# A change to a kernel

A Trainium2 kernel in raw Bass. Each change is traced through the code before it is run; then its result is given, and at the end why.

## The inputs

From the reference program:

~~~python
D_MODEL = 1024
BATCH = 1
SEQ = 512
DEPTH = 2
DEC_BATCH = 8
DEC_SEQ = 4
PAST_LEN = 4096
PAGE_SIZE = 128
N_MIXERS = 2
N_MLA_LAYERS = (DEPTH + 1) // 2
N_SWA_LAYERS = DEPTH // 2
RMS_EPS = 1e-6
ROPE_THETA = 10000.0
Q_BLOCK = 128
MLA_HEADS = 8
Q_LORA = 384
KV_LORA = 256
QK_NOPE = 128
QK_ROPE = 64
V_HEAD = 128
MLA_ROW = KV_LORA + QK_ROPE
MLA_SCALE = 1.0 / math.sqrt(QK_NOPE + QK_ROPE)
SWA_HEADS = 16
SWA_KV_HEADS = 4
SWA_GROUP = SWA_HEADS // SWA_KV_HEADS
SWA_HEAD_DIM = 64
WINDOW = 128
SWA_SCALE = 1.0 / math.sqrt(SWA_HEAD_DIM)
N_GROUPS = 4
EXPERTS_PER_GROUP = 8
N_EXPERTS = N_GROUPS * EXPERTS_PER_GROUP
TOP_K_IN_GROUP = 2
D_FF_EXPERT = 512
MOE_BLOCK = 128
kernel_name = 'hybrid_mla_swa_hmoe_step'
~~~

The reference program's inputs, by name, type and shape:

~~~text
x_prompt: float32 [1, 512, 1024]
x_sample: float32 [8, 4, 1024]
cache_mla: float32 [1, 320, 128, 320]
cache_swa_kv: float32 [1, 8, 128, 2, 4, 64]
page_table: int32 [8, 32]
norm_mix: float32 [2, 1024]
norm_ffn: float32 [2, 1024]
norm_final: float32 [1024]
mla_w_a: float32 [1, 1024, 704]
mla_q_norm: float32 [1, 384]
mla_wq_b: float32 [1, 384, 1536]
mla_kv_norm: float32 [1, 256]
mla_wkv_b: float32 [1, 256, 2048]
mla_wo: float32 [1, 1024, 1024]
swa_wqkv: float32 [1, 1024, 1536]
swa_bqkv: float32 [1, 1536]
swa_sinks: float32 [1, 16]
swa_wo: float32 [1, 1024, 1024]
swa_bo: float32 [1, 1024]
moe_w_group: float32 [2, 1024, 4]
moe_b_group: float32 [2, 4]
moe_w_expert: float32 [2, 1024, 32]
moe_b_expert: float32 [2, 32]
moe_w_gate: float32 [2, 32, 1024, 512]
moe_w_up: float32 [2, 32, 1024, 512]
moe_w_down: float32 [2, 32, 512, 1024]
~~~

## The kernel

This version passes the check below. Parts that the changes do not touch are left out, as marked.

~~~python
from contextlib import ExitStack
import concourse.bass as bass
from concourse import mybir
F32 = mybir.dt.float32
I32 = mybir.dt.int32
U32 = mybir.dt.uint32
ALU = mybir.AluOpType
ACT = mybir.ActivationFunctionType
X = mybir.AxisListType.X
XY = mybir.AxisListType.XY
P = 128
D = 1024
KD = D // P
SEQ, NB, NT = 512, 8, 4
NS = NB * NT
PT = SEQ // P
TILES = PT + 1
TOK = SEQ + NS
QL, CL, DR = 384, 256, 64
ROW = CL + DR
H, DN = 8, 128
PAIRS = H // 2
PAGES = 32
HALF, QUARTER = PAGES // 2, PAGES // 4
PARTS = 2 * NB
PHYS = 320
MLA_SCALE = 1.0 / (DN + DR) ** 0.5
UNITS = H * PT
PIECES, BY_ACT, BY_DVE = 9, 4, 5
AT_STEP = ((0, 1), (2,), (3,), (4,), (5,), (6,), (7,), (8,))
SH, SKV, SD = 16, 4, 64
SG = SH // SKV
SUNITS = SH // 2
WIN = 128
SWA_SCALE = 1.0 / SD ** 0.5
QKV = (SH + 2 * SKV) * SD
NE, NG, EG = 32, 4, 8
FF = 512
KF = FF // P
BLK = 64
MORE = (TOK + BLK - 1) // BLK - 1
LIST = 2 * TOK // BLK + 1
FAR = 4096.0
EPS = 1e-6
NEG = -1e30
AHEAD = 2
LOOK = 3
FETCHES = NE
EARLY = 2
INTO = (EARLY, FETCHES // 2)
MADE = NE // 2 - EARLY
SAVES = ((TILES + 1) // 2, TILES // 2)
STORES = NE // 2 + 1
DMA = 16
SUMS_SWA = (TILES, TILES + 1)
ROOT_MOE = (0, 7)
# ... lines 57 to 63 stand in the diff
OUT_MM = (("wo_mm", TILES + 1), ("wlong_mm", 23))
LAST_FIRST = (0, 1, 2, PT, PT - 1)
EVENTS = {
    "pool": "moe_done z_clear bo_added",
    "vector": """x_pad meansq h_ready hTb a_ms rows_ready cT_ready kv_dve qr_ready
        nm_ready o_m_ready wuk_dve qlat_ready nms_ready
        olat_ready oTs_ready wo_added lg_ready gsub_ready esub_ready sel_ready nb_ready
        list_ready lst_ready onehot_ready idx_ready hid_ready hidT_ready y1_ready y_added diag_ready
        keysT_ready qrep_dve y_ready zs_ready zp_ready zo_ready""",
    "scalar": """sumsq_ready root_ready hTa a_sq a_root cqT_ready q_act kv_act p_ready pT_m_ready oT_act
        wuk_act p_s_ready o_s_ready gexp_ready eexp_ready silu_ready y0_ready xeT_ready
        qrep_act pT_s_ready pTn_ready zpT_act""",
    "tensor": """hT_mm a_mm rowsT_mm q_mm swap_mm s_mm pT_mm o_mm oT_mm wuk_mm qlat_mm
        qk_mm new_mm pv_mm oc_mm oTs_mm wo_mm lg_mm rank_mm pre_mm
        listrow_mm idx_mm gu_mm ht_mm d_mm xt_mm
        qrep_mm pT_s_mm pTn_mm""",
}
LATER = {
    "wlong_ev": ("nm_ready", UNITS),
    "qkr_ready": ("kv_dve", BY_DVE * PAIRS),
    "wk_ev": ("qr_ready", PAIRS),
    "wscore_ev": ("pT_m_ready", UNITS),
    "wp_norm": ("o_m_ready", UNITS),
    "kb_dve": ("olat_ready", 1),
    "zpT_dve": ("nms_ready", PARTS + 1),
    "wq_ev": ("q_act", BY_ACT * PAIRS),
    "wexp": ("p_ready", UNITS),
    "wpT_ev": ("oT_act", H),
    "woT_ev": ("kv_act", 0),
    "kb_act": ("wuk_act", 3),
    "zexp": ("p_s_ready", PARTS + 1),
    "wlong_mm": ("s_mm", UNITS),
    "wk_mm": ("q_mm", PIECES * PAIRS),
    "wq_mm": ("swap_mm", 0),
    "wscore_mm": ("pT_mm", UNITS),
    "wpT_mm": ("o_mm", UNITS),
    "wpv_mm": ("oT_mm", 0),
    "kb_mm": ("wuk_mm", 4),
    "z_mm": ("new_mm", 1),
    "sum_mm": ("s_mm", UNITS + 23),
    "page_mm": ("a_mm", TILES),
    "direct_ready": ("a_ms", TILES),
    "first_mm": ("rowsT_mm", TILES),
    "first_act": ("cqT_ready", TILES),
    "first_dve": ("cT_ready", TILES),
    "third_pages0": ("w_a_in", 1),
# ... lines 110 to 115 stand in the diff
        mlaconst_in swaconst_in""",
    "sync": """x_first_in x_in w_a_in w_a_late_in wqp_in wkp_in pages0 pages1 wkvb_in wo_in rows_out gu0_in gu1_in gu2_in
        d0_in d1_in d2_in wqkv_in wo_w_in y_out0 y_out1 state_out windows_out cacheb_in ptab_in rw_in
        ybuf0 ybuf1 ybuf2""",
}
POOLS = TRANSFERS["pool"].split()
MORE_EVENTS = """more_marks more_idx_mm more_idx_cv more_xt_mm more_xeT more_gu_mm more_silu more_hid more_ht_mm
    more_hidT more_d_mm more_y0 more_y1 more_done"""
MORE_TRANSFERS = "more_weights more_gather0 more_gather1 more_scatter0 more_scatter1"
def slot_of(e):
    return (2 - e) % SLOTS
def cols(start, size):
    return slice(start, start + size) if isinstance(start, int) else bass.ds(start, size)
def rows_of(T):
    return NS if isinstance(T, int) and T == PT else P
class Arena:
    def __init__(self, mem, start, end):
        self.mem, self.at, self.end = mem, start, end
    def take(self, *shape, dt=F32):
        n = 1
        for size in shape:
            n *= size
        v = self.mem[:, self.at:self.at + n]
        self.at += n
        assert self.at <= self.end, (self.at, self.end)
        if dt is not F32:
            v = v.bitcast(dt)
        if len(shape) == 2:
            v = v.rearrange("p (a b) -> p a b", a=shape[0])
        elif len(shape) == 3:
            v = v.rearrange("p (a b c) -> p a b c", a=shape[0], b=shape[1])
        elif len(shape) == 4:
            v = v.rearrange("p (a b c d) -> p a b c d", a=shape[0], b=shape[1], c=shape[2])
        return v
def build(nc, a, o):
    with ExitStack() as ctx:
        WORDS = 53200
        mem = ctx.enter_context(nc.sbuf_tensor("mem", [P, WORDS], F32))
        ps = ctx.enter_context(nc.psum_tensor("ps", [P, 8, 512], F32))
        sig = {}
        for names in (*EVENTS.values(), *TRANSFERS.values()):
            for name in names.split():
                sig[name] = ctx.enter_context(nc.semaphore(name))
        for name in (MORE_EVENTS + " " + MORE_TRANSFERS).split():
            sig[name] = ctx.enter_context(nc.semaphore(name))
        sig["passed"] = ctx.enter_context(nc.semaphore("passed"))
        for name, (base, _) in LATER.items():
            sig[name] = sig[base]
        def happened(name, k):
            return k + AHEAD + (LATER[name][1] if name in LATER else 0)
        def landed(name, k):
            base, before = LATER.get(name, (name, 0))
            return (k + before if base in POOLS else k + before + AHEAD) * DMA
        def turnstile(eng):
            eng.sem_inc(sig["passed"], 1)
        def start_more(eng, L, names):
            if L:
                for name in names.split():
                    eng.sem_clear(sig["more_" + name])
        def start_counts(eng, which):
            for name in EVENTS.get(which, "").split():
                eng.sem_inc(sig[name], AHEAD)
            for name in TRANSFERS["sync"].split() if which == "sync" else ():
                eng.sem_inc(sig[name], AHEAD * DMA)
        keep = Arena(mem, 0, WORDS)
        x = keep.take(TILES * D)
        ident = keep.take(P)
        before = keep.take(P)
        ones = keep.take(P)
        slots = keep.take(BLK)
        idx = keep.take(NE)
        idxm = keep.take(NE)
        blkat = keep.take(MORE)
        epart = keep.take(1)
        tokcode = keep.take(2, TILES)
# ... lines 191 to 210 left out
        wgt = [[mem[:, at + n * KD * FF:at + (n + 1) * KD * FF] for n in range(3)] for at in slot_at]
# ... lines 212 to 237 left out
        qrS = m.take(PAIRS, NS)
# ... lines 239 to 299 left out
        hidT = r.take(KF, BLK)
# ... lines 301 to 370 left out
        rows_in = nc.dram_tensor("moe_rows_in", (TOK, D), F32, kind="Internal").ap()
        rows_back = nc.dram_tensor("moe_rows_back", (2 * TOK, D), F32, kind="Internal").ap()
# ... lines 373 to 385 left out
        def _(sp):
# ... lines 387 to 389 left out
            sp.dma_start(w_a[:, 0:KD // 2], w_a_src[:, 0:KD // 2]).then_inc(sig["w_a_in"], DMA)
            sp.dma_start(w_a[:, KD // 2:], w_a_src[:, KD // 2:]).then_inc(sig["w_a_late_in"], DMA)
            sp.dma_start(x[:, D:PT * D].rearrange("p (t d) -> p t d", t=PT - 1),
                         a["x_prompt"][0, P:].rearrange("(t p) d -> p t d", p=P)).then_inc(sig["x_in"], DMA)
            sp.wait_ge(sig["x_pad"], happened("x_pad", 1))
            sp.dma_start(xt(PT, NS), a["x_sample"].rearrange("b t d -> (b t) d")).then_inc(sig["x_in"], DMA)
            sp.dma_start(ptab[0:1, :], a["page_table"].rearrange("b n -> (b n)").unsqueeze(0)
                         ).then_inc(sig["ptab_in"], DMA)
            wq = a["mla_wq_b"][0].rearrange("(k p) n -> p k n", p=P)
            wkv = a["mla_wkv_b"][0].rearrange("(k p) n -> p k n", p=P)
            def rows_out(T):
                sp.wait_ge(sig["rows_ready"], happened("rows_ready", T + 1))
                n = rows_of(T)
                dst = (o["mla_rows_sample"][0].rearrange("b t c -> (b t) c") if n == NS
                       else o["mla_rows_prompt"][0, 0][cols(T * P, P), :])
                sp.dma_start(dst, rowbuf[0:n, :]).then_inc(sig["rows_out"], DMA)
            def load_pages(b):
                mine = [16 * i + j for i in range(2) for j in range(8)]
                at = [page for i in range(2) for page in page_numbers(mybir.EngineType.SP, b, mine[8 * i])]
                for n, j in enumerate(mine):
                    if n % 8 == 0:
                        sp.wait_ge(sig["page_mm"], happened("page_mm", 2 * (b - 2) + n // 8 + 1))
                    if n % 8 == 4:
                        sp.wait_ge(sig["pv_mm"], happened("pv_mm", 2 * (b - 2) + n // 8 + 1))
                    sp.dma_start(pages[b % 2][:, j, :], a["cache_mla"][0][bass.ds(at[n], 1)].rearrange("a p c -> p (a c)")
                                 ).then_inc(sig[f"pages{b % 2}" if n < 8 else f"third_pages{b % 2}"], DMA)
            def load_pair(j):
                sp.wait_ge(sig["q_mm"], happened("q_mm", PIECES * j - 2))
                for hh in range(2):
                    head = (2 * j + hh) * (DN + DR)
                    sp.dma_start(wqp[:, :, hh * DN:(hh + 1) * DN], wq[:, :, head:head + DN]).then_inc(sig["wqp_in"], DMA)
                    sp.dma_start(wqp[:, :, 2 * DN + hh * DR:2 * DN + (hh + 1) * DR], wq[:, :, head + DN:head + DN + DR]
                                 ).then_inc(sig["wqp_in"], DMA)
                sp.wait_ge(sig["q_mm"], happened("q_mm", PIECES * j))
                sp.dma_start(wkp, wkv[:, :, j * 4 * DN:(j + 1) * 4 * DN]).then_inc(sig["wkp_in"], DMA)
            load_pair(0)
            for L in range(2):
                sp.dma_start(gainT_ffn[:, L], a["norm_ffn"][L].rearrange("(p k) -> p k", k=KD)).then_inc(sig["rw_in"], DMA)
                sp.dma_start(rw[L][:, :, 0:NG], a["moe_w_group"][L].rearrange("(p k) n -> p k n", k=KD)
                             ).then_inc(sig["rw_in"], DMA)
                sp.dma_start(rw[L][:, :, NG:], a["moe_w_expert"][L].rearrange("(p k) n -> p k n", k=KD)
                             ).then_inc(sig["rw_in"], DMA)
            with sp.Fori(0, PT) as T:
                rows_out(T)
            rows_out(PT)
            wkv_heads = wkv.rearrange("p k (h c n) -> p k h c n", h=H, c=2)
            for j in range(1, PAIRS):
                if j == PAIRS - 1:
                    sp.wait_ge(sig["a_mm"], happened("a_mm", TILES))
                    sp.wait_ge(sig["sumsq_ready"], happened("sumsq_ready", TILES))
                    for k in range(2):
                        sp.dma_start(wuk[:, k], wkv_heads[:, k, :, 0, :]).then_inc(sig["wkvb_in"], DMA)
                load_pair(j)
            sp.wait_ge(sig["ptab_in"], landed("ptab_in", 1))
            for b in range(2, NB):
                load_pages(b)
            sp.wait_ge(sig["pv_mm"], happened("pv_mm", PARTS - 2))
            sp.dma_start(wo_m, a["mla_wo"][0].rearrange("(k p) n -> p k n", p=P)).then_inc(sig["wo_in"], DMA)
            sp.wait_ge(sig["qk_mm"], happened("qk_mm", PARTS))
            sp.dma_start(x[:, 0:PT * D].rearrange("p (t d) -> p t d", t=PT),
                         a["x_prompt"][0].rearrange("(t p) d -> p t d", p=P)).then_inc(sig["x_in"], DMA)
            for k in range(2):
                sp.dma_start(wuv[:, k], wkv_heads[:, k, :, 1, :]).then_inc(sig["wkvb_in"], DMA)
            def experts(L):
                start_more(sp, L, "weights")
                def gate_up(e, s):
                    for n, kind in enumerate(("gate", "up")):
                        sp.dma_start(wgt[s][n], a[f"moe_w_{kind}"][L][bass.ds(e, 1)].rearrange("a (p k) f -> p (a k f)", k=KD)
                                     ).then_inc(sig[f"gu{s}_in"], DMA)
# ... lines 459 to 464 stand in the diff
                def next_down(e, s):
                    sp.wait_ge(sig["d_mm"], happened("d_mm", NE * L + e - 2))
                    down(e, s)
                if L:
                    sp.wait_ge(sig["wlong_mm"], happened("wlong_mm", 3 * PT + 1))
                else:
                    sp.wait_ge(sig["pv_mm"], happened("pv_mm", PARTS))
                    gate_up(1, 1)
                    sp.wait_ge(sig["oc_mm"], happened("oc_mm", 1))
                    down(1, 1)
                    sp.wait_ge(sig["oTs_mm"], happened("oTs_mm", 1))
                gate_up(0, 2)
                down(0, 2)
                if L:
                    sp.wait_ge(sig["state_out"], landed("state_out", 2))
                    sp.wait_ge(sig["wpv_mm"], happened("wpv_mm", PT * SUNITS))
                    gate_up(1, 1)
                    down(1, 1)
                sp.wait_ge(sig[OUT_MM[L][0]], happened(*OUT_MM[L]))
                sp.wait_ge(sig["root_ready"], happened("root_ready", ROOT_MOE[L] + TILES))
                gate_up(2, 0)
                for b in range(2):
                    sp.wait_ge(sig[f"xn_out{b}"], landed(f"xn_out{b}", SAVES[b] * (L + 1)))
                down(2, 0)
                next_gate_up(SLOTS, slot_of(SLOTS))
                with sp.Fori(0, 9) as i:
# ... lines 491 to 499 stand in the diff
                    sp.wait_ge(sig["gu_mm"], happened("gu_mm", NE - 1))
                    sp.dma_start(flat[:, 0:ready], src[:, 0:ready]).then_inc(sig["wqkv_in"], DMA)
                    sp.wait_ge(sig["d_mm"], happened("d_mm", NE - 1))
                    sp.dma_start(flat[:, ready:], src[:, ready:]).then_inc(sig["wqkv_in"], DMA)
                sp.wait_ge(sig["d_mm"], happened("d_mm", NE * (L + 1)))
                n = sp.value_load(lst[0:1, 2 * NE - 1:2 * NE], min_val=0, max_val=LIST)
                with sp.If(n > 0):
                    with sp.Fori(0, n) as i:
                        sp.wait_ge(sig["more_d_mm"], i + 1)
                        e = sp.value_load(lst[0:1, bass.ds(i, 1)], min_val=0, max_val=NE - 1)
                        for n_, kind in enumerate(("gate", "up", "down")):
                            sp.dma_start(wgt[0][n_], a[f"moe_w_{kind}"][L][bass.ds(e, 1)]
                                         .rearrange("a (p k) f -> p (a k f)", k=KF if kind == "down" else KD)
                                         ).then_inc(sig["more_weights"], DMA)
                sp.wait_ge(sig["moe_done"], happened("moe_done", L + 1))
                for T in range(TILES):
                    if T >= 3:
                        sp.wait_ge(sig[f"ybuf{T % 3}"], landed(f"ybuf{T % 3}", BACKS[T % 3] * L + 1))
                    n = rows_of(T)
                    sp.dma_start(ybuf[T][0:n, :],
                                 rows_back[2 * T * P:2 * T * P + 2 * n, :].rearrange("(p c) d -> p (c d)", c=2)
                                 ).then_inc(sig[f"ybuf{T % 3}"], DMA)
            experts(0)
            kv = a["cache_swa_kv"][0].rearrange("b w s h d -> w s b (h d)")
            sp.dma_start(kbuf, kv[:, 0]).then_inc(sig["cacheb_in"], DMA)
            sp.dma_start(vbuf, kv[:, 1]).then_inc(sig["cacheb_in"], DMA)
            sp.wait_ge(sig["y_added"], happened("y_added", PT))
            sp.dma_start(wo_w, a["swa_wo"][0].rearrange("(k p) n -> p k n", p=P)).then_inc(sig["wo_w_in"], DMA)
            cache = a["cache_swa_kv"][0].rearrange("b w s h d -> b w (s h d)")
            out_s = o["swa_kv_sample"][0].rearrange("b w s h d -> b w (s h d)")
            sp.dma_start(out_s[:, 0:P - NT, :], cache[:, NT:P, :]).then_inc(sig["windows_out"], DMA)
            sp.wait_ge(sig["qkr_ready"], happened("qkr_ready", PT))
            sp.dma_start(o["swa_kv_prompt"][0, 0, :, 0].rearrange("p h d -> p (h d)"), qkr[:, SH * SD:]
                         ).then_inc(sig["state_out"], DMA)
            sp.dma_start(o["swa_kv_prompt"][0, 0, :, 1].rearrange("p h d -> p (h d)"), vb[:, PT - 1, :]
                         ).then_inc(sig["state_out"], DMA)
            sp.wait_ge(sig["qkr_ready"], happened("qkr_ready", TILES))
            for b in range(NB):
                for part, src in ((0, qkr[:, SH * SD:]), (1, vb[:, PT, :])):
                    sp.dma_start(out_s[b, P - NT:P, part * SKV * SD:(part + 1) * SKV * SD],
                                 src[b * NT:(b + 1) * NT, :]).then_inc(sig["windows_out"], DMA)
            sp.wait_ge(sig["windows_out"], landed("windows_out", 1 + 2 * NB))
            experts(1)
            for T in range(TILES):
                sp.wait_ge(sig["y_ready"], happened("y_ready", T + 1))
                n = rows_of(T)
                dst = o["y_prompt"][0][T * P:(T + 1) * P, :] if T < PT else o["y_sample"].rearrange("b t d -> (b t) d")
                sp.dma_start(dst, h_fin[0:n, T, :]).then_inc(sig[f"y_out{T % 2}"], DMA)
            sp.wait_ge(sig["rows_out"], landed("rows_out", TILES))
            sp.wait_ge(sig["state_out"], landed("state_out", 2))
            sp.wait_ge(sig["y_out0"], landed("y_out0", 3))
            sp.wait_ge(sig["y_out1"], landed("y_out1", 2))
        @block.gpsimd
        def _(g):
            start_counts(g, "pool")
            def row(ap, n=P):
                return ap.unsqueeze(0).broadcast_to([n, ap.shape[0]])
            g.dma_start(consts, a["c_consts"]).then_inc(sig["consts_in"], DMA)
            g.dma_start(gainT_m, a["norm_mix"][0].rearrange("(p k) -> p k", k=KD)).then_inc(sig["gain_in"], DMA)
            g.dma_start(gainT, a["norm_mix"][1].rearrange("(p k) -> p k", k=KD)).then_inc(sig["swaconst_in"], DMA)
            g.wait_ge(sig["w_a_in"], landed("w_a_in", 1))
            for dst, src in ((qgain, row(a["mla_q_norm"][0])), (kvgain, row(a["mla_kv_norm"][0])),
                             (cos_tok, a["c_cos_tok"]), (sin_tok, a["c_sin_tok"]), (causal[:, SEQ - P:], a["c_causal"]), (swap, a["c_swap"]), (cosT, a["c_cosT"]), (sinT, a["c_sinT"])):
                g.dma_start(dst, src).then_inc(sig["mlaconst_in"], DMA)
            def load_pages(b, par, first):
                with g.Fori(first, PAGES) as j:
                    page = g.value_load(ptab[0:1, bass.ds(b * PAGES + j, 1)], min_val=0, max_val=PHYS - 1)
                    g.dma_start(pages_flat[par][:, bass.ds(j * ROW, ROW)],
                                a["cache_mla"][0][bass.ds(page, 1)].rearrange("a p c -> p (a c)")
# ... lines 569 to 571 left out
            g.wait_ge(sig["ptab_in"], landed("ptab_in", 1))
# ... lines 573 to 577 left out
            for b in range(2, NB):
                mine = [16 * i + 8 + j for i in range(2) for j in range(8)]
                at = [page for i in range(2) for page in page_numbers(mybir.EngineType.Pool, b, mine[8 * i])]
                for n, j in enumerate(mine):
# ... lines 582 to 587 left out
            def experts(L):
# ... lines 589 to 603 left out
                for n_, T in enumerate(LAST_FIRST):
# ... lines 605 to 615 left out
                def fetch(q, b):
                    g.wait_ge(sig["idx_ready"], happened("idx_ready", FETCHES * L + q + 1))
                    turnstile(g)
                    if not isinstance(q, int) or q > 2:
# ... lines 620 to 690 left out
        def _(act):
# ... lines 692 to 736 left out
            def latent(T):
# ... lines 738 to 740 left out
                c = slice(n, 2 * n) if T == PT else slice(0, n)
# ... lines 742 to 817 left out
            for u in range(UNITS):
# ... lines 819 to 821 left out
                if j + 1 < PAIRS:
# ... lines 823 to 850 left out
            def weights_T(u):
                act.wait_ge(sig["pv_mm"], happened("pv_mm", max(u - 1, 0)))
                act.wait_ge(sig["pT_s_mm"], happened("pT_s_mm", u + 1))
                for i in range(4):
                    rows = slice(32 * i, 32 * (i + 1))
# ... lines 856 to 874 left out
            def experts(L):
# ... lines 876 to 903 left out
                def silu(e, b):
                    act.wait_ge(sig["gu_mm"], happened("gu_mm", NE * L + e + 1))
                    act.wait_ge(sig["hid_ready"], happened("hid_ready", NE * L + e))
                    act.activation(sg[BLK:2 * BLK, :], ps[0:BLK, b, :], ACT.Silu).then_inc(sig["silu_ready"], 1)
                def rows_back_0(e, i, b):
                    act.wait_ge(sig["d_mm"], happened("d_mm", NE * L + e + 1))
# ... lines 910 to 914 left out
                def follow(i, b):
                    e = 2 * i + b
                    silu(e + 1, 1 - b)
                    if b and not (isinstance(i, int) and i + 2 in (EARLY, NE // 2)):
# ... lines 919 to 1043 left out
        def _(v):
# ... lines 1045 to 1066 left out
            def latent(T):
                n = rows_of(T)
                A = 2 + 4 * (T % 2)
                ch = slice(n, 2 * n) if T == PT else slice(0, n)
                v.wait_ge(sig["sumsq_ready"], happened("sumsq_ready", T + 1))
                for at in ([slice(0, n), ch] if T == PT else [ch]):
                    v.tensor_scalar(ams[at, 2:3], sumsq[0:n, cols(T, 1)], 1.0 / D, EPS, ALU.mult, ALU.add)
                v.drain()
                at = slice(0, ch.stop)
# ... lines 1076 to 1174 left out
            def new_scores():
# ... lines 1176 to 1178 left out
                for b in range(NB):
                    at, g = slice(b % 4 * NS, (b % 4 + 1) * NS), b // 4
# ... lines 1181 to 1219 left out
            for u in range(UNITS):
# ... lines 1221 to 1224 left out
                if j + 1 < PAIRS:
# ... lines 1226 to 1229 left out
                if u == UNITS - 12:
                    v.wait_ge(sig["rw_in"], landed("rw_in", 6))
# ... lines 1232 to 1234 left out
            def largest(u):
                b, at = u // 2, slice(u, u + 1)
# ... lines 1237 to 1387 left out
            def experts(L):
# ... lines 1389 to 1482 left out
                def hidden(e, b, i=None):
                    if not (isinstance(e, int) and e + LOOK >= FETCHES):
                        v.wait_ge(sig["idx_mm"], happened("idx_mm", FETCHES * L + e + LOOK - 1))
                        mark(e + LOOK, 1 - b)
                    if i is not None and not (isinstance(i, int) and i + 2 in (EARLY, NE // 2)):
# ... lines 1488 to 1495 left out
                def hidden_T(e, b):
                    if not (isinstance(e, int) and e + LOOK >= FETCHES):
                        numbers(e + LOOK, 1 - b)
                    v.wait_ge(sig["ht_mm"], happened("ht_mm", NE * L + e + 1))
                    v.wait_ge(sig["d_mm"], happened("d_mm", NE * L + e))
                    v.tensor_copy(hidT, ps[:, 6, 0:KF * BLK].rearrange("p (k t) -> p k t", k=KF)
                                  ).then_inc(sig["hidT_ready"], 1)
                def rows_back_1(e, i, b):
# ... lines 1504 to 1506 left out
                    v.wait_ge(sig["d_mm"], happened("d_mm", NE * L + e + 1))
                    v.tensor_copy(ye[b][0:BLK, FF:D], ps[BLK:2 * BLK, 2 + b, :]).then_inc(sig["y1_ready"], 1)
                def follow(i, b):
                    e = 2 * i + b
                    if b:
                        hidden(e + 1, 0)
                        if not (isinstance(i, int) and i + 2 in (EARLY, NE // 2)):
# ... lines 1514 to 1517 left out
                    if b == 0 and isinstance(i, int) and i < EARLY:
# ... lines 1519 to 1548 left out
                with v.If(n > 0):
                    with v.Fori(0, n) as i:
# ... lines 1551 to 1567 left out
                        v.tensor_copy(hidT, ps[:, 6, 0:KF * BLK].rearrange("p (k t) -> p k t", k=KF)
# ... lines 1569 to 1571 left out
            def combine(L, T):
                n = rows_of(T)
                v.wait_ge(sig[f"ybuf{T % 3}"], landed(f"ybuf{T % 3}", BACKS[T % 3] * L + T // 3 + 1))
                for part, weight in enumerate((gate1, gate2)):
                    v.scalar_tensor_tensor(out=xt(T, n), in0=ybuf[T][0:n, part * D:(part + 1) * D],
# ... lines 1577 to 1596 left out
            def turn(T, out):
# ... lines 1598 to 1678 left out
            turn(0, 0)
            turn(0, 1)
# ... lines 1681 to 1690 left out
            for q in range(PT * SUNITS):
# ... lines 1692 to 1695 left out
                if T < 3:
                    if u < 2:
                        turn(T + 1, u)
# ... lines 1699 to 1709 left out
                if T == 2:
# ... lines 1711 to 1714 left out
                    if u == 4:
                        turn(PT, 0)
                    if u == 5:
                        add_out(0, 14, 1)
                        turn(PT, 1)
# ... lines 1720 to 1816 left out
            for T in range(1, TILES, 2):
                for part, weight in enumerate((gate1, gate2)):
                    v.tensor_scalar(diag[:, T // 2, part, :], ident, weight[:, T:T + 1], None, ALU.mult)
# ... lines 1820 to 1842 left out
        def _(pe):
# ... lines 1844 to 1858 left out
            def latent(T):
# ... lines 1860 to 1862 left out
                for k in range(KD):
# ... lines 1864 to 1871 left out
                    for part, c0, c1 in ((0, 0, QL), (1, QL, QL + ROW)):
                        at = part * n if T == PT else 0
                        last = mm(ps[at:at + n, A + part, 0:c1 - c0], hT_m[T % 2][:, k, 0:n], w_a[:, k, c0:c1], k == 0, k == KD - 1)
# ... lines 1875 to 1897 left out
            def piece(j, n):
                bank, par = 6 + n % 2, j % 2
                if n == 0:
                    pe.wait_ge(sig["wqp_in"], landed("wqp_in", 4 * (j + 1)))
# ... lines 1902 to 1904 left out
                if n == 1:
                    pe.wait_ge(sig["q_act"], happened("q_act", BY_ACT * j))
                    for part in range(3):
                        for k in range(3):
                            last = mm(ps[:, 7, part * NS:(part + 1) * NS], wqp[:, k, part * DN:(part + 1) * DN],
# ... lines 1910 to 1915 left out
                if n in (3, 4):
                    pe.wait_ge(sig["wkp_in"], landed("wkp_in", j + 1))
# ... lines 1918 to 1967 left out
            def sample_queries(q):
                if q < 2:
                    if q == 0:
                        pe.wait_ge(sig["wkvb_in"], landed("wkvb_in", 2))
                        pe.wait_ge(sig["q_act"], happened("q_act", BY_ACT * PAIRS))
                        pe.wait_ge(sig["kv_dve"], happened("kv_dve", BY_DVE * PAIRS))
# ... lines 1974 to 1989 left out
                if 3 <= q < 6:
# ... lines 1991 to 1993 left out
                    for n in range(2 * (q - 3), min(2 * (q - 2), 5)):
# ... lines 1995 to 1999 left out
                        for j in range(2 * n, 2 * n + 2):
                            rows, from_ = (slice(0, P), qlat[:, j // 4]) if j < 8 else (slice(0, DR), qmix[0:DR])
# ... lines 2002 to 2016 left out
            for u in range(UNITS):
# ... lines 2018 to 2020 left out
                if j + 1 < PAIRS:
# ... lines 2022 to 2029 left out
            def scores(u, j0, j1):
# ... lines 2031 to 2034 left out
                for j in range(j0, j1):
                    for r in range(2):
                        rows = slice(64 * r, 64 * (r + 1))
# ... lines 2038 to 2107 left out
            pe.wait_ge(sig["wo_in"], landed("wo_in", 1))
# ... lines 2109 to 2117 left out
            pe.wait_ge(sig["wkvb_in"], landed("wkvb_in", 4))
# ... lines 2119 to 2140 left out
                for _ in range(n):
                    mm(ps[:, 7, :], ident, mem[:, TILES * D:TILES * D + FF], True, True)
            def experts(L):
                f = 2 * L + 1
                start_more(pe, L, "idx_mm xt_mm gu_mm ht_mm d_mm")
                pe.sem_inc(sig["more_d_mm"], 1)
                pe.wait_ge(sig["lg_ready"], happened("lg_ready", TILES * L + PT))
                keep_busy(8)
                pe.wait_ge(sig["sel_ready"], happened("sel_ready", L + 1))
                sel, direct = te_both[L][4], directs[L]
                mm(ps[:, 3, 0:TILES * NE], before, sel, True, False)
                for U in range(PT):
                    mm(ps[:, 3, (U + 1) * NE:TILES * NE], ones,
                       sel[:, U, :].unsqueeze(1).broadcast_to([P, PT - U, NE]), False, U == PT - 1)
                for T in range(TILES):
                    last = mm(ps[0:NE, 4, 0:1], sel[:, T, :], ones[:, 0:1], T == 0, T == TILES - 1)
                last.then_inc(sig["rank_mm"], 1)
                def numbers(q, b):
                    pe.wait_ge(sig["onehot_ready"], happened("onehot_ready", FETCHES * L + q + 1))
                    pe.wait_ge(sig["idx_ready"], happened("idx_ready", FETCHES * L + q))
                    turnstile(pe)
                    for T in range(TILES):
                        last = mm(ps[0:BLK, 4, 2 * b:2 * b + 2], onehot[b][:, T, :],
                                  code[:, :, T, cols(q, 1)].rearrange("p c a -> p (c a)"), T == 0, T == TILES - 1)
                    last.then_inc(sig["idx_mm"], 1)
                def rows_made(k):
                    pe.wait_ge(sig["direct_ready"], happened("direct_ready", MADE * L + k - EARLY + 1))
                    pe.wait_ge(sig["first_act"], happened("first_act", MADE * L + k - EARLY))
                    turnstile(pe)
                    pe.wait_ge(sig["first_dve"], happened("first_dve", MADE * L + k - EARLY))
                    for T in range(TILES):
                        for c in range(2):
                            last = mm(ps[c * BLK:(c + 1) * BLK, 7, :], marks[:, T, :], xt(T, P, c * FF, (c + 1) * FF),
                                      T == 0, T == TILES - 1)
                    last.then_inc(sig["first_mm"], 1)
                def fetched_T(q, b, k):
                    if b:
                        pe.wait_ge(sig["gathered1"], landed("gathered1", INTO[1] * L + k + 1))
                    elif isinstance(k, int) and k <= EARLY:
                        pe.wait_ge(sig["gathered0"], landed("gathered0", INTO[0] * L + k))
                    else:
                        pe.wait_ge(sig["first_act"], happened("first_act", MADE * L + k - EARLY + 1))
                        turnstile(pe)
                        pe.wait_ge(sig["first_dve"], happened("first_dve", MADE * L + k - EARLY + 1))
                    turnstile(pe)
                    pe.wait_ge(sig["xeT_ready"], happened("xeT_ready", NE * L + q))
                    turnstile(pe)
                    for k in range(KD):
                        last = flip(ps[:, 5, k * BLK:(k + 1) * BLK], xe[b][0:BLK, k:D:KD])
                    last.then_inc(sig["xt_mm"], 1)
                pe.wait_ge(sig["direct_ready"], happened("direct_ready", MADE * L + 1))
                for T in range(TILES):
                    for c in range(2):
                        rows = xt(T).rearrange("p (f k) -> p f k", k=KD)[:, :, 4 * c:4 * c + 4]
                        last = mm(ps[c * BLK:(c + 1) * BLK, 5, :].rearrange("p (f k) -> p f k", k=4), direct[:, T, :], rows,
                                  T == 0, T == TILES - 1)
                last.then_inc(sig["first_mm"], 1)
                numbers(0, 0)
                pe.wait_ge(sig["first_act"], happened("first_act", MADE * L + 1))
                pe.wait_ge(sig["first_dve"], happened("first_dve", MADE * L + 1))
                for k in range(KD):
                    last = flip(ps[:, 5 + k // 4 * 2, k % 4 * BLK:(k % 4 + 1) * BLK], sg[k // 4 * BLK:(k // 4 + 1) * BLK, k % 4:FF:4])
                last.then_inc(sig["xt_mm"], 1)
                numbers(1, 1)
                def place(i, r):
                    s = slot_of(r)
                    return 6 * i + r, r % 2, s, LOADS[s] * L + 2 * i + r // SLOTS + 1
                def gate_up(i, r):
                    e, b, s, turn = place(i, r)
# ... lines 2210 to 2217 stand in the diff
                    last.then_inc(sig["gu_mm"], 1)
                def hidden_T(e):
                    pe.wait_ge(sig["hid_ready"], happened("hid_ready", NE * L + e + 1))
                    turnstile(pe)
                    pe.wait_ge(sig["hidT_ready"], happened("hidT_ready", NE * L + e))
                    turnstile(pe)
                    for k in range(KF):
                        last = flip(ps[:, 6, k * BLK:(k + 1) * BLK], hid[0:BLK, k:FF:KF])
                    last.then_inc(sig["ht_mm"], 1)
                def turns(i, r):
                    e, b, _, _ = place(i, r)
                    if not (isinstance(e, int) and e + 1 >= NE):
                        fetched_T(e + 1, 1 - b, 3 * i + (r + 1) // 2)
                    if not (isinstance(e, int) and e + LOOK >= FETCHES):
                        numbers(e + LOOK, 1 - b)
# ... lines 2233 to 2245 stand in the diff
                    last.then_inc(sig["d_mm"], 1)
                def follow(i, r):
                    down(i, r)
                    turns(i, r + 1)
                    gate_up(i, r + 2)
                    k = 3 * i + r // 2 + 2
                    if r % 2 == 0 and not (isinstance(k, int) and (k <= EARLY or k >= NE // 2)):
                        rows_made(k)
                gate_up(0, 0)
                pe.wait_ge(sig["nb_ready"], happened("nb_ready", L + 1))
                mm(ps[0:NE, 3, 8:9], before[0:NE, 0:NE], lt[0:NE, 1:2], True, True).then_inc(sig["pre_mm"], 1)
                numbers(2, 0)
                fetched_T(1, 1, 0)
                gate_up(0, 1)
                numbers(3, 1)
                hidden_T(0)
                pe.wait_ge(sig["list_ready"], happened("list_ready", L + 1))
                entry = lt[0:NE, 32:32 + LIST]
                mm(ps[0:1, 3, 16:16 + LIST], epart[0:NE, :], entry, True, True)
                mm(ps[0:1, 3, 40:41], lt[0:NE, 1:2], ones[0:NE, 0:1], True, True)
                mm(ps[:, 3, 64:64 + LIST], jrep[0:NE, :], entry, True, True).then_inc(sig["listrow_mm"], 1)
                for r in range(6):
                    follow(0, r)
                with pe.Fori(1, NE // 6 - 1) as i:
                    for r in range(6):
                        follow(i, r)
                for r in range(6):
                    follow(NE // 6 - 1, r)
                down(NE // 6, 0)
                turns(NE // 6, 1)
                down(NE // 6, 1)
                pe.wait_ge(sig["xeT_ready"], happened("xeT_ready", NE * (L + 1)))
                pe.wait_ge(sig["idx_ready"], happened("idx_ready", FETCHES * (L + 1)))
                pe.wait_ge(sig["y0_ready"], happened("y0_ready", NE * (L + 1)))
                pe.wait_ge(sig["y1_ready"], happened("y1_ready", NE * (L + 1)))
                n = pe.value_load(lst[0:1, 2 * NE - 1:2 * NE], min_val=0, max_val=LIST)
                with pe.If(n > 0):
                    with pe.Fori(0, n) as i:
                        e = pe.value_load(lst[0:1, bass.ds(i, 1)], min_val=0, max_val=NE - 1)
                        pe.wait_ge(sig["more_marks"], i + 1)
                        turnstile(pe)
                        for T in range(TILES):
                            last = mm(ps[0:BLK, 4, 0:2], onehot[0][:, T, :],
                                      code[:, :, T, bass.ds(e, 1)].rearrange("p c a -> p (c a)"), T == 0, T == TILES - 1)
                        last.then_inc(sig["more_idx_mm"], 1)
                        pe.wait_ge(sig[f"more_gather{L}"], (i + 1) * DMA)
                        turnstile(pe)
                        for k in range(KD):
                            last = flip(ps[:, 5, k * BLK:(k + 1) * BLK], xe[0][0:BLK, k:D:KD])
                        last.then_inc(sig["more_xt_mm"], 1)
                        pe.wait_ge(sig["more_xeT"], i + 1)
                        turnstile(pe)
                        pe.wait_ge(sig["more_weights"], (i + 1) * 3 * DMA)
                        turnstile(pe)
                        for k in range(KD):
                            for part in range(2):
                                last = mm(ps[part * BLK:(part + 1) * BLK, 0, :], xeT[0][:, k, :],
                                          wgt[0][part][:, k * FF:(k + 1) * FF], k == 0, k == KD - 1)
                        last.then_inc(sig["more_gu_mm"], 1)
                        pe.wait_ge(sig["more_hid"], i + 1)
                        turnstile(pe)
                        for k in range(KF):
                            last = flip(ps[:, 6, k * BLK:(k + 1) * BLK], hid[0:BLK, k:FF:KF])
                        last.then_inc(sig["more_ht_mm"], 1)
                        pe.wait_ge(sig["more_hidT"], i + 1)
                        turnstile(pe)
                        for k in range(KF):
                            for part in range(2):
                                last = mm(ps[part * BLK:(part + 1) * BLK, 2, :], hidT[:, k, :],
                                          wgt[0][2][:, k * D + part * FF:k * D + (part + 1) * FF], k == 0, k == KF - 1)
# ... lines 2316 to 2387 left out
            def values(q):
# ... lines 2389 to 2394 left out
                for i, t in enumerate(spans):
# ... lines 2396 to 2427 left out
            for q in range(PT * SUNITS):
# ... lines 2429 to 2441 left out
                if T == 2:
# ... lines 2443 to 2452 left out
                    if u == 7:
# ... lines 2454 to 2456 left out
                        for b in range(NB):
                            for g in range(SKV):
                                at, rows = slice(g * NS, (g + 1) * NS), slice(g % 2 * SD, (g % 2 + 1) * SD)
# ... lines 2460 to 2463 left out
                if T == 3:
# ... lines 2465 to 2481 left out
                    if u == 7:
                        pe.wait_ge(sig["zpT_act"], happened("zpT_act", 2))
                        pe.wait_ge(sig["zpT_dve"], happened("zpT_dve", 2))
                        for g in range(SKV):
                            to, at = slice(g % 2 * SD, (g % 2 + 1) * SD), g // 2 * NB * SG * NT
                            mm(ps[to, 4, at:at + NB * SG * NT].rearrange("p (b r) -> p b r", b=NB), vb[0:NS, PT, g * SD:(g + 1) * SD],
                               pTn_z[0:NS, :, g * NS:g * NS + SG * NT], g < 2, False)
                        for b in range(NB):
                            for g in range(SKV):
                                to = slice(g % 2 * SD, (g % 2 + 1) * SD)
# ... lines 2492 to 2521 left out
            for T in range(1, TILES, 2):
                pe.wait_ge(sig[f"ybuf{T % 3}"], landed(f"ybuf{T % 3}", BACKS[T % 3] + T // 3 + 1))
                for c in range(2):
                    out_ = ps[:, 6 * (T // 2) + c, :]
                    mm(out_, ident, xt(T, P, c * FF, (c + 1) * FF), True, False)
                    for part in range(2):
                        last = mm(out_, diag[:, T // 2, part, :], ybuf[T][:, part * D + c * FF:part * D + (c + 1) * FF], False, part == 1)
                last.then_inc(sig["sum_mm"], 1)
_INS = ["x_prompt", "x_sample", "cache_mla", "cache_swa_kv", "page_table", "norm_mix", "norm_ffn", "norm_final",
        "mla_w_a", "mla_q_norm", "mla_wq_b", "mla_kv_norm", "mla_wkv_b", "mla_wo", "swa_wqkv", "swa_bqkv",
        "swa_sinks", "swa_wo", "swa_bo", "moe_w_group", "moe_b_group", "moe_w_expert", "moe_b_expert",
        "moe_w_gate", "moe_w_up", "moe_w_down"]
# ... lines 2534 to 2572 left out
def kernel(**inputs):
# ... lines 2574 to 2579 left out
    a = {name: nc.dram_tensor(f"in_{name}", v.shape, mybir.dt.from_np(v.dtype), kind="ExternalInput").ap()
         for name, v in arrays.items()}
    o = {name: nc.dram_tensor(f"out_{name}", shape, F32, kind="ExternalOutput").ap() for name, shape in _OUTS}
    build(nc, a, o)
    r = run_bass_kernel_spmd(nc, [{f"in_{name}": v for name, v in arrays.items()}], core_ids=[0])
    return tuple(r.results[0][f"out_{name}"] for name, _ in _OUTS)
~~~

## The check

Each version is built for the chip and then run in the instruction-level simulator with its race detector on. The run must end, and the outputs must be finite and agree with the reference within bounds. A version can fail by a data race, a semaphore race, a deadlock, NaN or inf, wrong values, a read of memory that it has not written, or a refusal by the build. The simulator fills memory that was never written with NaN and refuses most reads of bytes that still belong to an earlier tile.

## Change 1, to the kernel above

~~~diff
--- before.py
+++ after.py
@@ -57,7 +57,8 @@
 ROOT_SWA = (5, 6)
 ROOT_END = 12
 SLOTS = 3
-LOADS = tuple(sum((2 - e) % SLOTS == s for e in range(NE)) for s in range(SLOTS))
+LOADS = tuple(sum((2 - e) % SLOTS == s for e in range(NE - 1)) for s in range(SLOTS))
+PARTS_LAST = 4
 LOGITS = ((6, 7), (2, 4))
 NORMED = (None, 0, None, TILES)
 BACKS = (2, 2, 1)
@@ -110,6 +111,12 @@
     "third_pages1": ("w_a_late_in", 1),
     "fourth_pages0": ("consts_in", 1),
     "fourth_pages1": ("mlaconst_in", 10),
+    "last_gu0": ("wqp_in", 4 * PAIRS),
+    "last_gu1": ("wkp_in", PAIRS),
+    "last_gu2": ("wkvb_in", 4),
+    "last_gu3": ("ptab_in", 1),
+    "last_d0": ("rw_in", 6),
+    "last_d1": ("wo_in", 1),
 }
 TRANSFERS = {
     "pool": """gain_in consts_in xn_out0 xn_out1 gathered0 gathered1 scattered0 scattered1 late_pages0 late_pages1
@@ -459,6 +466,20 @@
                 def down(e, s):
                     sp.dma_start(wgt[s][2], a["moe_w_down"][L][bass.ds(e, 1)].rearrange("a (p k) n -> p (a k n)", k=KF)
                                  ).then_inc(sig[f"d{s}_in"], DMA)
+                def last_gate_up():
+                    s, n = slot_of(NE - 1), KD // PARTS_LAST
+                    for part in range(PARTS_LAST):
+                        ks = slice(part * n, (part + 1) * n)
+                        for i, kind in enumerate(("gate", "up")):
+                            sp.dma_start(wgt[s][i].rearrange("p (k f) -> p k f", k=KD)[:, ks],
+                                         a[f"moe_w_{kind}"][L][NE - 1].rearrange("(p k) f -> p k f", k=KD)[:, ks]
+                                         ).then_inc(sig[f"last_gu{part}"], DMA)
+                def last_down():
+                    for part in range(2):
+                        ks = slice(part * KF // 2, (part + 1) * KF // 2)
+                        sp.dma_start(wgt[slot_of(NE - 1)][2].rearrange("p (k n) -> p k n", k=KF)[:, ks],
+                                     a["moe_w_down"][L][NE - 1].rearrange("(p k) n -> p k n", k=KF)[:, ks]
+                                     ).then_inc(sig[f"last_d{part}"], DMA)
                 def next_gate_up(e, s):
                     sp.wait_ge(sig["gu_mm"], happened("gu_mm", NE * L + e - 2))
                     gate_up(e, s)
@@ -491,9 +512,11 @@
                     for r in range(SLOTS):
                         next_gate_up(SLOTS * (i + 1) + r + 1, slot_of(r + 1))
                         next_down(SLOTS * (i + 1) + r, slot_of(r))
-                next_gate_up(NE - 1, slot_of(NE - 1))
-                for e in range(NE - 2, NE):
-                    next_down(e, slot_of(e))
+                sp.wait_ge(sig["gu_mm"], happened("gu_mm", NE * L + NE - 3))
+                last_gate_up()
+                next_down(NE - 2, slot_of(NE - 2))
+                sp.wait_ge(sig["d_mm"], happened("d_mm", NE * L + NE - 3))
+                last_down()
                 if L == 0:
                     ready = 2 * KD * FF
                     flat, src = wqkv.rearrange("p k n -> p (k n)"), a["swa_wqkv"][0].rearrange("(p k) n -> p (k n)", k=KD)
@@ -2210,8 +2233,13 @@
                     pe.wait_ge(sig["xeT_ready"], happened("xeT_ready", NE * L + e + 1))
                     pe.wait_ge(sig["hid_ready"], happened("hid_ready", NE * L + e - 1))
                     turnstile(pe)
-                    pe.wait_ge(sig[f"gu{s}_in"], landed(f"gu{s}_in", 2 * turn))
+                    last_one = isinstance(e, int) and e == NE - 1
+                    if not last_one:
+                        pe.wait_ge(sig[f"gu{s}_in"], landed(f"gu{s}_in", 2 * turn))
                     for k in range(KD):
+                        if last_one and k % (KD // PARTS_LAST) == 0:
+                            part = f"last_gu{k // (KD // PARTS_LAST)}"
+                            pe.wait_ge(sig[part], landed(part, 2 * (L + 1)))
                         for part in range(2):
                             last = mm(ps[part * BLK:(part + 1) * BLK, b, :], xeT[b][:, k, :],
                                       wgt[s][part][:, k * FF:(k + 1) * FF], k == 0, k == KD - 1)
@@ -2233,13 +2261,18 @@
                     hidden_T(e)
                 def down(i, r):
                     e, b, s, turn = place(i, r)
-                    pe.wait_ge(sig[f"d{s}_in"], landed(f"d{s}_in", turn))
+                    last_one = isinstance(e, int) and e == NE - 1
+                    if not last_one:
+                        pe.wait_ge(sig[f"d{s}_in"], landed(f"d{s}_in", turn))
                     pe.wait_ge(sig["hidT_ready"], happened("hidT_ready", NE * L + e + 1))
                     turnstile(pe)
                     pe.wait_ge(sig["y0_ready"], happened("y0_ready", NE * L + e - 1))
                     turnstile(pe)
                     pe.wait_ge(sig["y1_ready"], happened("y1_ready", NE * L + e - 1))
                     for k in range(KF):
+                        if last_one and k % (KF // 2) == 0:
+                            part = f"last_d{k // (KF // 2)}"
+                            pe.wait_ge(sig[part], landed(part, L + 1))
                         for part in range(2):
                             last = mm(ps[part * BLK:(part + 1) * BLK, 2 + b, :], hidT[:, k, :],
                                       wgt[s][2][:, k * D + part * FF:k * D + (part + 1) * FF], k == 0, k == KF - 1)
~~~

### Trace

1. The hunks, in diff order.
- Constants: `LOADS` now counts `range(NE - 1)`, and `PARTS_LAST = 4` is new.
- `LATER`: six names are added on the semaphores `wqp_in`, `wkp_in`, `wkvb_in`, `ptab_in`, `rw_in` and `wo_in`.
- SP helpers: `last_gate_up` issues eight DMAs into `wgt[s][0]` and `wgt[s][1]`; `last_down` issues two into `wgt[s][2]`.
- SP tail: the load of expert 31 goes through these helpers, with waits on `gu_mm` and `d_mm`.
- PE `gate_up`: for e = 31 the `gu{s}_in` wait becomes a wait every second k.
- PE `down`: for e = 31 the `d{s}_in` wait becomes waits at k = 0 and k = 2.

2. `LOADS`. `slot_of(31)` = (2 - 31) % 3 = 1. The old values were 10 (e = 2..29), 11 (1..31) and 11 (0..30). The new ones are (10, 10, 11). On `gu1_in` and `d1_in` the SP now posts for e = 1, 4, ..., 28 only, which is 10 per layer. The PE computes `LOADS[s] * L + 2 * i + r // SLOTS + 1`. For e = 28 as (4, 4) it is 10L + 8 + 1 + 1 = 10L + 10. In layer 1, e = 1 gives 11, the eleventh load. For e = 30 as (4, 6), slot 2 gives 11L + 11, and as (5, 0) in `down` it gives 11L + 10 + 0 + 1, the same value. Had `LOADS` stayed at 11, layer 1 would have hung; it was changed, so the counts agree.

3. Does any load get lost or doubled on the SP? `Fori(0, 9)` with r = 0..2 calls `next_gate_up(3(i+1)+r+1)`, e = 4..30, and `next_down(3(i+1)+r)`, e = 3..29. The first trip is gate 4, down 3, then 5/4 and 6/5. A middle trip, i = 4, is gate 16, down 15. The last is gate 28..30, down 27..29. After it come gate 31, down 30 and down 31, each once.

4. Is slot 1 free when it is overwritten? The old wait for e = 31 was `NE * L + e - 2` = 32L + 29. The new one is `NE * L + NE - 3` = 32L + 29. `gu_mm` at 29 means that experts 0..28 have finished gate/up, and slot 1 last held expert 28. For down, `happened("d_mm", NE * L + NE - 3)` is also 29, so expert 28's down is finished. `next_down(30)` waits for 28, which covers expert 27 in slot 2. All ten writes are behind the last reads.

5. Semaphore bases, each against its earlier increments. `load_pair` runs for j = 0..3 with 2 x 2 `wqp_in` and one `wkp_in`: 16 and 4, matching `4 * PAIRS` and `PAIRS`. `wkvb_in` gets two for `wuk` and two for `wuv`: 4. `ptab_in` gets 1. `rw_in` gets 3 x 2 = 6. `wo_in` gets 1 from `wo_m`; the SWA weight uses `wo_w_in`. None of these bases is in `POOLS`, so `landed` adds `AHEAD`, which `start_counts(sp)` supplies. `sig[name] = sig[base]` provides the handles.

6. Values of the new waits. For gu0 in layer 0, (2 + 16 + 2) x 16 = 320, against a standing 288 plus two DMAs; in layer 1 it is 352 after two more. For gu1, (2 + 4 + 2) x 16 = 128, then 160. gu2 has the same base count of 4 and gives 128, then 160. For gu3, (2 + 1 + 2) x 16 = 80, then 112. For d0, (1 + 6 + 2) x 16 = 144, then 160. For d1, (1 + 1 + 2) x 16 = 64, then 80. Each equals the total issued so far, so no wait can be left short or for ever.

7. Can the gate DMA and the up DMA of a part, both in flight on one semaphore, meet the wait early? The Trainium skill's DMA page warns that an intermediate value says nothing about which bytes landed. Here the wait asks for the full sum of both, so every one of the increments is needed. The eight DMAs are spread over four different semaphores, so a later part cannot fill an earlier part's count.

8. Can a new increment meet an old wait? The PE waits for `wqp_in` 4(j+1), `wkp_in` j+1, `wkvb_in` 4 and `wo_in` 1 in the MLA code, before its own `experts(0)`. The SP issues the last expert only after `gu_mm` 29 from inside `experts(0)`. The vector engine waits for `rw_in` 6 at `u == UNITS - 12`, before its own expert code, whose `sel_ready` the PE needs. GpSimd waits for `ptab_in` before its `experts`, whose gathers feed `gu_mm`. In layer 1 the SP's wait for `gu_mm` 32 + 29 follows the PE's layer-0 waits in PE order. A wait in an omitted line cannot be inspected; every printed wait is ordered before the new increments.

9. Layout. `wgt[s][i]` is [128, 4096]; `"p (k f) -> p k f"` with k = 8 gives [128, 8, 512], and part 0 takes k = 0..1, part 3 takes 6..7. The source `"(p k) f -> p k f"` holds the same rows as the old `"a (p k) f -> p (a k f)"`. The PE reads `k * FF` onward and waits at k = 0, 2, 4, 6 for gu0..gu3. For down, `part * KF // 2` is 0 and 2, with ends 2 and 4; the view is [128, 4, 1024], and the PE reads `k * D + part * FF`, waiting at k = 0 and 2. Each read is behind the part that holds it. Partitions come from dim 0 alone, as the Trainium skill's SBUF page demands, and later dims stay inside the row.

10. Is the static branch taken only where it should be? `gate_up` for 31 comes from `follow(4, 5)` as `gate_up(4, 7)`: e = 31 is an int, and s = (2 - 7) % 3 = 1. `down(5, 1)` gives e = 31, s = 1. Inside `Fori(1, 4)` e is symbolic and at most 18 + 7 = 25, so the ordinary wait is right. The name `part` is first a string and then rebound by `for part in range(2)`; the string is made anew at each next even k, after its wait is used, so nothing is mixed.

11. PE neighbours. In `gate_up`, the first new wait stands where the old one stood. Later waits sit between matmuls of open accumulation groups; a wait neither writes PSUM nor alters the bits, and no other PE instruction enters the group. In `down`, `y1_ready` is now followed directly by the `last_d0` wait without `turnstile`. Two adjacent waits before a PE array instruction already occur at `first_act` and `first_dve` before `flip`, so the form builds. The removed early `d1_in` wait guarded only `wgt[1][2]`, which is now guarded by d0 and d1.

12. Could there be a cycle? For `gate_up(31)` the PE needs the DMAs issued after `gu_mm` 29, and experts 0..28 come earlier in PE order. The SP next needs `d_mm` 28, then 29; `down(28)` is in `follow(4, 4)`, before the PE reaches `gate_up(31)`. `down(31)` is the PE's last. No cycle forms.

13. What follows. The `wqkv` load after the last expert needs `gu_mm` 31, so experts 0..30 are done, and then `d_mm` 31. Its size, 8 x 1536 = 12288 words, is one slot's three arrays, and its first part is 2 x 4096. The line placing it is left out, but its waits and their position behind the slot-1 issue are unchanged. Layer 1 refills slot 1 only after `wpv_mm`, past the PE's waits for all ten DMAs. SBUF does not grow, and no semaphore is added.

14. Weighing. No printed line yields a fault. The riskiest access is the PE's read of `wgt[1]` in quarters while later quarters are landing; it is closed by `pe.wait_ge(sig[part], landed(part, 2 * (L + 1)))` with distinct bases whose totals match. What risk remains is an unprinted wait on a reused semaphore. The forecast is a pass.

Verdict before the run: it passes the check (chance of passing: 90 in 100).

### Result

The version passed the check. It also gave the right result on a Trainium2 chip.

## Why change 1 passed

A near version failed with a semaphore race:

~~~text
SemaphoreRace: PE (I-10181) waits for semaphore $233 last_gu_in >= 64, which can be met by SP (I-930) (incremented it to 48), SP (I-931) (incremented it to 64) and also by SP (I-936) (incremented it to 144), SP (I-937) (incremented it to 160): on hardware the wait may pass after either.
~~~

From that version to this one:

~~~diff
--- before.py
+++ after.py
@@ -112,4 +112,10 @@
     "fourth_pages0": ("consts_in", 1),
     "fourth_pages1": ("mlaconst_in", 10),
+    "last_gu0": ("wqp_in", 4 * PAIRS),
+    "last_gu1": ("wkp_in", PAIRS),
+    "last_gu2": ("wkvb_in", 4),
+    "last_gu3": ("ptab_in", 1),
+    "last_d0": ("rw_in", 6),
+    "last_d1": ("wo_in", 1),
 }
 TRANSFERS = {
@@ -118,5 +124,5 @@
     "sync": """x_first_in x_in w_a_in w_a_late_in wqp_in wkp_in pages0 pages1 wkvb_in wo_in rows_out gu0_in gu1_in gu2_in
         d0_in d1_in d2_in wqkv_in wo_w_in y_out0 y_out1 state_out windows_out cacheb_in ptab_in rw_in
-        ybuf0 ybuf1 ybuf2 last_gu_in last_d_in""",
+        ybuf0 ybuf1 ybuf2""",
 }
 POOLS = TRANSFERS["pool"].split()
@@ -468,10 +474,11 @@
                             sp.dma_start(wgt[s][i].rearrange("p (k f) -> p k f", k=KD)[:, ks],
                                          a[f"moe_w_{kind}"][L][NE - 1].rearrange("(p k) f -> p k f", k=KD)[:, ks]
-                                         ).then_inc(sig["last_gu_in"], DMA)
+                                         ).then_inc(sig[f"last_gu{part}"], DMA)
                 def last_down():
-                    for k in range(KF):
-                        sp.dma_start(wgt[slot_of(NE - 1)][2].rearrange("p (k n) -> p k n", k=KF)[:, k:k + 1],
-                                     a["moe_w_down"][L][NE - 1].rearrange("(p k) n -> p k n", k=KF)[:, k:k + 1]
-                                     ).then_inc(sig["last_d_in"], DMA)
+                    for part in range(2):
+                        ks = slice(part * KF // 2, (part + 1) * KF // 2)
+                        sp.dma_start(wgt[slot_of(NE - 1)][2].rearrange("p (k n) -> p k n", k=KF)[:, ks],
+                                     a["moe_w_down"][L][NE - 1].rearrange("(p k) n -> p k n", k=KF)[:, ks]
+                                     ).then_inc(sig[f"last_d{part}"], DMA)
                 def next_gate_up(e, s):
                     sp.wait_ge(sig["gu_mm"], happened("gu_mm", NE * L + e - 2))
@@ -2232,6 +2239,6 @@
                     for k in range(KD):
                         if last_one and k % (KD // PARTS_LAST) == 0:
-                            loaded = 2 * (PARTS_LAST * L + k // (KD // PARTS_LAST) + 1)
-                            pe.wait_ge(sig["last_gu_in"], landed("last_gu_in", loaded))
+                            part = f"last_gu{k // (KD // PARTS_LAST)}"
+                            pe.wait_ge(sig[part], landed(part, 2 * (L + 1)))
                         for part in range(2):
                             last = mm(ps[part * BLK:(part + 1) * BLK, b, :], xeT[b][:, k, :],
@@ -2264,6 +2271,7 @@
                     pe.wait_ge(sig["y1_ready"], happened("y1_ready", NE * L + e - 1))
                     for k in range(KF):
-                        if last_one:
-                            pe.wait_ge(sig["last_d_in"], landed("last_d_in", KF * L + k + 1))
+                        if last_one and k % (KF // 2) == 0:
+                            part = f"last_d{k // (KF // 2)}"
+                            pe.wait_ge(sig[part], landed(part, L + 1))
                         for part in range(2):
                             last = mm(ps[part * BLK:(part + 1) * BLK, 2 + b, :], hidT[:, k, :],
~~~

The delicate place is the PE's first read of expert 31's weights while later parts are still in flight. `last_gate_up` issues eight DMAs with no wait between them.

In the near version all eight incremented `last_gu_in`. It starts at 32, the first pair brings it to 64, and the eighth DMA to 160. PE I-10181 waited for 64, and the message says that SP I-936 and I-937 can meet that wait as well as I-930 and I-931. These are likely part 3 against part 0. The wait could then pass before k = 0 and 1 had landed.

Here `.then_inc(sig[f"last_gu{part}"], DMA)` gives each part its own semaphore, and `landed(part, 2 * (L + 1))` asks for everything issued on it so far: 320 on `wqp_in` in layer 0, above a settled 288. The pair shares a semaphore, but the wait needs both. Old waits on the reused semaphores lie before the new increments.

`last_down` had the same form, with one wait per k on `last_d_in`. The message does not name it; it is likely the same race, and `last_d0` and `last_d1` remove it.

The rule is on the Trainium skill's DMA page: engines finish independently, so a partial count does not say whose data landed. The message states the same.

The trace in hindsight. The forecast was right. Step 7 decided it: full sum for the pair, separate semaphores for the parts. Steps 5 and 6 support it: bases 16, 4, 4, 1, 6, 1 and targets 320, 128, 128, 80, 144, 64 in layer 0, then 352, 160, 160, 112, 160, 80, all recounted and equal to the issued totals. Step 2's `LOADS` of (10, 10, 11) and step 4's 32L + 29 also recount. Step 8 rested partly on left-out lines, for waits on the reused semaphores, and step 13 on the left-out placement of `wqkv`; the pass settles both for the simulator's check. The near version on a chip is not run.

To carry over. When one load is split into DMAs in flight together and the reader waits part by part, check that each part has its own semaphore and that each wait equals the whole total issued on it, leaving out only increments ordered after the wait or after the increments that it counts. If a semaphore is reused, check also its base count and that the new increments are ordered after its old waits, or after the increments that those waits counted.
